# A change to a kernel

A Trainium2 kernel in raw Bass. Each change is traced through the code before it is run; then its result is given, and at the end why.

## The inputs

From the reference program:

~~~python
D_MODEL = 1024
BATCH = 1
SEQ = 512
DEPTH = 1
D_MIX = D_MODEL
HEAD_DIM = 64
RWKV_WIDTH = D_MIX // 2
SB_WIDTH = D_MIX - RWKV_WIDTH
RWKV_HEADS = RWKV_WIDTH // HEAD_DIM
SB_HEADS = SB_WIDTH // HEAD_DIM
DECAY_LORA = 64
ICLR_LORA = 64
SHIFT_COLS = 3 * RWKV_WIDTH + DECAY_LORA + ICLR_LORA
RWKV_COLS = SHIFT_COLS + RWKV_WIDTH
SB_COLS = 4 * SB_WIDTH
IN_COLS = RWKV_COLS + SB_COLS
Q_BLOCK = 128
NORM_EPS = 1e-6
GN_EPS = 64e-5
N_MIXERS = 4
CHUNK = 64
CONV_K = 5
PLE_DIM = 256
GDN_QK_HEADS = 8
GDN_V_HEADS = 16
GDN_HEAD_DIM = 128
GDN_KEY_WIDTH = GDN_QK_HEADS * GDN_HEAD_DIM
GDN_VAL_WIDTH = GDN_V_HEADS * GDN_HEAD_DIM
GDN_CONV_CH = 2 * GDN_KEY_WIDTH + GDN_VAL_WIDTH
GDN_IN = GDN_CONV_CH + GDN_VAL_WIDTH + 4 * GDN_V_HEADS
M2_D_INNER = 2 * D_MODEL
M2_HEAD_DIM = 64
M2_HEADS = M2_D_INNER // M2_HEAD_DIM
M2_GROUPS = 4
M2_HEADS_PER_GROUP = M2_HEADS // M2_GROUPS
M2_STATE = 128
M2_CONV_CH = M2_D_INNER + 2 * M2_GROUPS * M2_STATE
HG_EXPAND = 128
GLA_HEADS = 4
def setup_inputs(seed=0):
    out = dict(first_inputs(seed))
    for name, value in second_inputs(seed + 1).items():
        if name != "x":
            out[name + "_2"] = value
    return out
def setup_inputs(seed=0):
    import zlib
    import numpy as np
    out = dict(_drawn_inputs(seed))
    spreads = {}
    factors = {'decay_w2': 3.48,
     'k_k': 6.434,
     'k_a': 4.229,
     'rwkv_ln_w': 4.797,
     'rwkv_ln_b': 7.968,
     'sb_norm_g': 4.571,
     'gdn_norm_w_2': 5.218,
     'moe_b_group_2': 140.477,
     'moe_b_router_2': 18.805}
    for name, (base, spread) in spreads.items():
        noise = np.random.default_rng([zlib.crc32(name.encode()), seed]).standard_normal(out[name].shape)
        drawn = base * np.exp(spread * noise) if base else spread * noise
        out[name] = jnp.asarray(drawn.astype(out[name].dtype))
    for name, factor in factors.items():
        out[name] = (out[name] * factor).astype(out[name].dtype)
    return out
~~~

## The kernel

This version passes the check below. Parts that the changes do not touch are left out, as marked.

~~~python
from contextlib import ExitStack
import math
import numpy as np
import concourse.bass as bass
from concourse import mybir
F32 = mybir.dt.float32
BF16 = mybir.dt.bfloat16
U8 = mybir.dt.uint8
U32 = mybir.dt.uint32
I32 = mybir.dt.int32
ALU = mybir.AluOpType
ACT = mybir.ActivationFunctionType
X_AXIS = mybir.AxisListType.X
P = 128
SEQ, D = 512, 1024
NT = SEQ // P
ND = D // P
HD = 64
# ... lines 19 to 25 left out
QKH, VH = 8, 16
# ... lines 27 to 31 left out
LEVELS = 7
CLAMP = 80.0
LNCLAMP = 44.0
class Steps:
    def __init__(self, book, sem, name, unit=1):
        self.names = book.setdefault(name, {})
        self.sem, self.unit, self.k, self.i = sem, unit, 0, None
        self.per = self.names.get("per iteration")
        self.owed = 0
    def step(self, name=None):
        self.k += 1
        if name is not None:
            self.names[name] = self.k
        n, self.owed = 1 + self.owed, 0
        return self.sem, self.unit * n
# ... lines 47 to 57 left out
    def at(self, name, i=None):
        if "steps" in self.names or "per iteration" in self.names:
            return self.sem, self.value(self.names[name], i)
        return self.sem, self.value(self.names.get(name, 1), i)
# ... lines 62 to 71 left out
    def begin(self, i):
        self.k, self.i = 0, i
# ... lines 74 to 79 left out
def build(nc, a, out, book):
# ... lines 81 to 83 left out
    def sem(name):
        return ctx.enter_context(nc.semaphore(name))
    def steps(name, unit=1):
# ... lines 87 to 91 left out
    ident = sb("ident", [P, P])
# ... lines 93 to 109 left out
    ps = ctx.enter_context(nc.psum_tensor("ps", [P, 8, 512], F32))
# ... lines 111 to 139 left out
    def rows(name):
# ... lines 141 to 184 left out
        for name, at, n in PARAMS:
# ... lines 186 to 204 left out
        act.activation(rstd, rstd, ACT.Exp, scale=-0.5).then_inc(*su_act.step("rstd"))
# ... lines 206 to 238 left out
        for lv in range(LEVELS - 1):
# ... lines 240 to 407 left out
        t, h, mm = bank // 2, bank % 2, None
# ... lines 409 to 459 left out
    def _(pe):
# ... lines 461 to 495 left out
        def body(n, last):
# ... lines 497 to 512 left out
            for j in range(2):
                r = slice(j * HD, j * HD + HD)
                mm = pe.matmul(ps[:, 7 - j, :], w2a2[r, :], lora[r, :], start=True, stop=True)
                mm.then_inc(*rw_pe.step("decay a"))
# ... lines 517 to 549 left out
            for c in range(NT):
                cs = slice(c * P, c * P + P)
# ... lines 552 to 559 left out
            for c in range(NT):
                cs = slice(c * P, c * P + P)
# ... lines 562 to 609 left out
            for lv in range(1, LEVELS):
                top, joined = lv == LEVELS - 1, lv == LEVELS - 2
# ... lines 612 to 639 left out
                for h in range(2):
                    pe.wait_ge(*rw_act.at(f"T {h} {lv}" if top else f"V {h} {lv}", n))
# ... lines 642 to 676 left out
            for c in range(NT):
                cs = slice(c * P, c * P + P)
# ... lines 679 to 730 left out
    def _(act):
# ... lines 732 to 735 left out
        S = lo_act
# ... lines 737 to 752 left out
        S = rw_act
        rw_act.credit(act)
        def body(n, last):
# ... lines 756 to 780 left out
            act.activation(kk, kk, ACT.Exp, scale=-0.5, bias=lnshift[:, 0:1]).then_inc(*rw_act.step("kk rsqrt"))
# ... lines 782 to 835 left out
            act.wait_ge(*rw_dve.at("silu g", n))
# ... lines 837 to 860 left out
    def _(pool):
# ... lines 862 to 865 left out
        S = lo_pool
# ... lines 867 to 873 left out
        pool.tensor_copy(mask_by[:], ident[:]).then_inc(*lo_pool.step())
# ... lines 875 to 879 left out
        S = rw_pool
# ... lines 881 to 898 left out
    def _(dve):
# ... lines 900 to 905 left out
        S = lo_dve
# ... lines 907 to 917 left out
        dve.wait_ge(*lo_pe.at("gate rows"))
# ... lines 919 to 921 left out
        S = rw_dve
        rw_dve.credit(dve)
        def body(n, last):
# ... lines 925 to 928 left out
            dve.wait_ge(*rw_pe.at("decay a", n))
# ... lines 930 to 954 left out
            for c in range(NT):
                cs = slice(c * P, c * P + P)
                dve.tensor_tensor_scan(gsum[:, cs], ones[:], sig[:, 0, cs], 0.0, ALU.mult, ALU.add).then_inc(*rw_dve.step())
# ... lines 958 to 965 left out
            dve.wait_ge(*rw_act.at("kk rsqrt", n))
# ... lines 967 to 1003 left out
            dve.wait_ge(*rw_act.at("sigmoid g", n))
            link(dve.tensor_tensor(sg, sg, gpair, ALU.mult), "silu g")
            for lv in range(1, LEVELS):
# ... lines 1007 to 1021 left out
                if lv == 2:
                    dve.wait_ge(*rw_act.at("sb sigmoid", n))
# ... lines 1024 to 1065 left out
    o1_g = sem("out1_g_in")
    @runs("sync")
    def _(sp):
        after(sp, STICK)
        sp.dma_start(grow, flat("final_g").to_broadcast([P, D])).then_inc(o1_g, 16)
# ... lines 1071 to 1146 left out
    cv = take(4, SEQ)
# ... lines 1148 to 1150 left out
    ktok, vtb = take(NT, P), take(NT, 4, P)
# ... lines 1152 to 1154 left out
    XD = take(4, SEQ)
    attnT = take(NT, 4, P)
    oacc = take(NT, 2, P)
    QUANT = 7
    pre = take(QUANT, NT, 32)
    pcg = take(QUANT, NT, 4)
# ... lines 1161 to 1191 left out
    LOOPS = QKH - 1
    ab_pe, ab_dve, ab_act, ab_pool = steps("gates_products"), steps("gates_vector"), steps("gates_scalar"), steps("gates_pool")
    ab_in, gd_in, gz_in = sem("gates_in"), steps("gdn_weights_in", 16), steps("gdn_z_weights_in", 16)
    gq0_in, gz0_in = sem("gdn_first_weights_in"), sem("gdn_first_z_weights_in")
    gate_rows = nc.dram_tensor("gate_rows", (HD, SEQ), F32, kind="Internal").ap()
    gr_out, gr_in = sem("gate_rows_out"), steps("gate_rows_in", 16)
# ... lines 1198 to 1200 left out
    first = Stage(steps("first_head_products"), steps("first_head_vector"), steps("first_head_scalar"))
    loop = Stage(steps("heads_products"), steps("heads_vector"), steps("heads_scalar"))
# ... lines 1203 to 1221 left out
    ORDER = (1, 0, 2, 3)
    PLACE = {j: k for k, j in enumerate(ORDER)}
    BASE = 4
# ... lines 1225 to 1230 left out
    def _(sp):
# ... lines 1232 to 1236 left out
        sp.dma_start(alog, flat("gdn_a_log_2").to_broadcast([P, 32])).then_inc(ab_in, 16)
        sp.dma_start(dtb, flat("gdn_dt_bias_2").to_broadcast([P, 32])).then_inc(ab_in, 16)
        sp.dma_start(nw, a["gdn_norm_w_2"].flatten().rearrange("(p a) -> p a", a=1)).then_inc(ab_in, 16)
        sp.dma_start(wz, g_in[:, :, GDN_CONV:GDN_CONV + 2 * P]).then_inc(gz0_in, 16)
        sp.wait_ge(*ab_act.at("rows"))
        sp.dma_start(gate_rows, gcT[0:HD, :]).then_inc(gr_out, 16)
        sp.wait_ge(gr_out, 16)
        for d in range(2):
            rows = gate_rows.flatten().rearrange("(a n) -> a n", a=1)[:, 48 * d * SEQ:(48 * d + 2) * SEQ]
            sp.dma_start(XD[:, 2 * d:2 * d + 2, :].rearrange("p b t -> p (b t)"), rows.to_broadcast([P, 2 * SEQ])).then_inc(gr_in.sem, 16)
        sp.wait_ge(*first.pe.at("projected"))
        for dst, c0, each in qkv_cols:
# ... lines 1249 to 1254 stand in the diff
                rows = gate_rows.flatten().rearrange("(a n) -> a n", a=1)[:, at]
                sp.dma_start(XD[:, 2 * d:2 * d + 2, :].rearrange("p b t -> p (b t)"), rows.to_broadcast([P, 2 * SEQ])).then_inc(*gr_in.step("in"))
        with sp.Fori(0, LOOPS - 1) as i:
# ... lines 1258 to 1276 stand in the diff
        def gates():
            gate_columns(pe, NT - 1).then_inc(*ab_pe.step("ab"))
        def gate_sums():
# ... lines 1280 to 1288 left out
            mm.then_inc(*ab_pe.step("rows"))
            ab_pe.close()
        def project(s, j, half):
            k0 = PLACE[j]
            if half == 0:
                if k0 == 0:
                    pe.wait_ge(gq0_in, 48)
                if k0 == 1 and s.ago:
                    pe.wait_ge(*gd_in.at("in", s.ago.i))
                    pe.wait_ge(*s.ago.act.at(f"T 1 {LEVELS - 1}", s.ago.i))
                if k0 == 2 and not s.ago:
                    pe.wait_ge(*s.dve.at(f"conv {ORDER[0]}", s.i))
                if k0 == 2 and s.ago:
                    pe.wait_ge(*s.ago.dve.at(f"T 1 {LEVELS - 1}", s.ago.i))
                if k0 == 3:
                    pe.wait_ge(*s.dve.at(f"conv {ORDER[1]}", s.i))
            for k in range(4 * half, 4 * half + 4):
                mm = pe.matmul(ps[:, bank_of(s, j), :], wg[:, k, j * P:(j + 1) * P], hT[:, k, :], start=(k == 0), stop=(k == ND - 1))
            if half:
                mm.then_inc(*s.pe.step("projected" if k0 == 3 else f"proj {j}"))
        def next_k(s, ks):
            if s.i == LOOPS - 1:
                if ks[-1] == ND - 1:
                    s.pe.skip("next k")
                return
            if ks[0] == 0:
                pe.wait_ge(*gd_in.at("in", -1 if s.i is None else s.i))
                pe.wait_ge(*s.dve.at("qk masked", s.i))
            j = ORDER[0]
            for k in ks:
                mm = pe.matmul(ps[:, 6, :], wg[:, k, j * P:(j + 1) * P], hT[:, k, :], start=(k == 0), stop=(k == ND - 1))
            if ks[-1] == ND - 1:
                mm.then_inc(*s.pe.step("next k"))
        def z_part(s, t, ks=range(ND)):
            if t == 0 and ks[0] == 0:
                pe.wait_ge(*(gz_in.at("in", s.ago.i) if s.ago else (gz0_in, 16)))
                pe.wait_ge(*s.act.at("norm ln 0", s.i))
                pe.wait_ge(*s.act.at("norm ln 1", s.i))
            if t == 2 and ks[0] == 0 and s.ago:
                pe.wait_ge(*s.dve.at(f"o {NT - 1}", s.i))
            for k in ks:
                mm = pe.matmul(ps[:, 4 if t < 2 else 1, 256 * (t % 2):256 * (t % 2) + 256], hT[:, k, t * P:(t + 1) * P],
                               wz[:, k, :], start=(k == 0), stop=(k == ND - 1))
            if t % 2 and ks[-1] == ND - 1:
# ... lines 1333 to 1338 stand in the diff
                mm = pe.matmul(ps[:, 0, 256 * d:256 * d + 256], qkc[:, 1, cs], fl(St[:, 2 * d:2 * d + 2, :]), start=True, stop=True)
            mm.then_inc(*s.pe.step(f"kS {st}"))
            for d in range(2):
                cs = slice(cc[d] * P, cc[d] * P + P)
                mm = pe.matmul(ps[:, 2, 256 * d:256 * d + 256], qkc[:, 0, cs], fl(St[:, 2 * d:2 * d + 2, :]), start=True, stop=True)
            mm.then_inc(*s.pe.step(f"qS {st}"))
        def solved(s, st):
# ... lines 1346 to 1352 stand in the diff
                pe.wait_ge(*s.dve.at(f"R {st}", s.i))
            for b in range(4):
                rhs = vtb[:, cc[b // 2], b, :] if st == 0 else Rr[:, b, :]
                mm = pe.matmul(ps[:, 0, b * P:(b + 1) * P], TTg[:, b // 2, 2 * cc[b // 2] + b % 2, :], rhs, start=True, stop=True)
            mm.then_inc(*s.pe.step(f"v' {st}"))
        def state_update(s, st):
            cc = blocks(st)
            pe.wait_ge(*s.dve.at(f"v'd {st}", s.i))
            if st:
                pe.wait_ge(*s.act.at(f"qS {st}", s.i))
            for d in range(2):
                mm = pe.matmul(ps[:, 2, 256 * d:256 * d + 256], ktok[:, cc[d], :], fl(vnd[:, 2 * d:2 * d + 2, :]), start=True, stop=True)
            mm.then_inc(*s.pe.step(f"dS {st}"))
        def attended(s, st):
            cc = blocks(st)
            pe.wait_ge(*s.act.at(f"v' {st}", s.i))
# ... lines 1369 to 1375 stand in the diff
        def norm(s, j):
            pe.wait_ge(*s.act.at(f"square {j}", s.i))
            if s.ago and s.i != 0:
                pe.wait_ge(*s.act.at(f"ago y {PLACE[j]}", s.i))
            if not s.ago:
                pe.wait_ge(*ab_act.at("rows"))
            pe.matmul(ps[:, 3 + PLACE[j], :], ones[:], ctmp[j], start=True, stop=True).then_inc(*s.pe.step(f"norm {j}"))
        def k_squares(s):
            pe.wait_ge(*s.dve.at("unit 1", s.i))
            if s.ago:
                pe.wait_ge(*s.dve.at("conv 2", s.i))
            for c in range(NT):
                cs = slice(c * P, c * P + P)
                mm = pe.matmul(ps[:, 5, cs], cv[:, 1, cs], cv[:, 1, cs], start=True, stop=True)
            mm.then_inc(*s.pe.step("k k"))
        def k_q_products(s):
            pe.wait_ge(*s.dve.at("unit 0", s.i))
            pe.wait_ge(*s.dve.at("conv 2", s.i))
            for c in range(NT):
                cs = slice(c * P, c * P + P)
                mm = pe.matmul(ps[:, 6, cs], cv[:, 1, cs], cv[:, 0, cs], start=True, stop=True)
            mm.then_inc(*s.pe.step("k q"))
        def v_tokens(s):
            for j in (2, 3):
                pe.wait_ge(*s.dve.at(f"silu {j}", s.i))
            pe.wait_ge(*s.act.at("z raw 1", s.i))
# ... lines 1402 to 1408 stand in the diff
            for c in range(NT):
                cs = slice(c * P, c * P + P)
                mm = pe.transpose(ps[:, 4, cs], cv[:, 1, cs], ident[:])
            mm.then_inc(*s.pe.step("k tokens"))
        def y_columns(s, ago):
# ... lines 1414 to 1419 left out
            for e in range(2):
                for c in range(NT):
                    mm = pe.transpose(ps[:, 3 + e, c * P:(c + 1) * P], oacc[:, c, e, :], ident[:])
                mm.then_inc(*s.pe.step(f"{kind}o^T {e}"))
        def levels(s, scan):
            for lv in range(BASE, LEVELS):
                top, joined = lv == LEVELS - 1, lv == LEVELS - 2
                for st in range(3):
                    if st < 2:
                        g = st
                        pe.wait_ge(*s.dve.at("based" if lv == BASE else f"T {g} {lv - 1}", s.i))
# ... lines 1431 to 1433 left out
                        if top:
# ... lines 1435 to 1443 left out
                        else:
                            for m in range(8):
                                d, k = mat(m, g)
                                for q in HALF:
# ... lines 1448 to 1454 stand in the diff
                                d, k = mat(m, g)
# ... lines 1456 to 1471 stand in the diff
                        if not top:
                            pe.wait_ge(*s.dve.at("based" if lv == BASE else f"turned {g} {lv}", s.i))
                        pe.nop().then_inc(admitted, 1)
                        for m in PAIRED:
# ... lines 1476 to 1479 left out
                            else:
                                for q in (HALF[m // 4],) if top else HALF:
# ... lines 1482 to 1488 stand in the diff
        k_, q_, v0, v1 = ORDER
        s = first
        gates()
        project(s, k_, 0)
        project(s, k_, 1)
        for j in (q_, v0):
            project(s, j, 0)
            project(s, j, 1)
        gate_sums()
        norm(s, k_)
        norm(s, q_)
        project(s, v1, 0)
        k_squares(s)
        project(s, v1, 1)
        k_q_products(s)
        z_part(s, 0)
        z_part(s, 1)
        z_part(s, 2)
        k_tokens(s)
        z_part(s, 3)
# ... lines 1509 to 1511 left out
        loop.pe.credit(pe)
        for i in range(LOOPS):
            s = turn_of(i)
            s.pe.begin(i)
# ... lines 1516 to 1544 stand in the diff
            z_part(s, 3)
            levels(s, True)
# ... lines 1547 to 1550 left out
        solved(s, 0)
        first_part(pe, 6, 2, 3)
        y_columns(s, True)
        state_update(s, 0)
        attended(s, 0)
        state_products(s, 1)
        first_part(pe, 6, 3, 4)
        solved(s, 1)
# ... lines 1559 to 1579 left out
    def _(act):
        def link(ins, S, name=None):
# ... lines 1582 to 1584 left out
        S = ab_act
# ... lines 1586 to 1595 left out
        def gate_sums():
            act.wait_ge(*ab_pe.at("rows"))
            for d in range(2):
                r = slice(32 * d, 32 * d + 32)
                act.activation(gcT[r, :], ps[r, 2 + d, :], ACT.Copy).then_inc(*S.step("rows"))
# ... lines 1601 to 1604 left out
        def centre(s, j):
            if s.ago and PLACE[j] == 0:
                act.wait_ge(*s.ago.pe.at("next k", s.ago.i))
            else:
                act.wait_ge(*s.pe.at("projected" if PLACE[j] == 3 else f"proj {j}", s.i))
            act.wait_ge(*s.dve.at("taps", s.i))
            act.activation(cv[:, j, :], ps[:, bank_of(s, j), :], ACT.Copy, scale=taps[:, TAPS // 2, j:j + 1])\
               .then_inc(*s.act.step(f"centre {j}"))
        def sigmoid(s, j):
            act.wait_ge(*s.dve.at(f"clamped {j}", s.i))
            link(act.activation(ctmp[j], ctmp[j], ACT.Exp, scale=-1.0), s.act)
            link(act.activation(ctmp[j], ctmp[j], ACT.Ln, bias=1.0), s.act)
            act.activation(ctmp[j], ctmp[j], ACT.Exp, scale=-1.0).then_inc(*s.act.step(f"sigmoid {j}"))
        def square(s, j):
            act.wait_ge(*s.dve.at(f"silu {j}", s.i))
            act.activation(ctmp[j], cv[:, j, :], ACT.Square).then_inc(*s.act.step(f"square {j}"))
        def rsqrt(s, j):
            act.wait_ge(*s.pe.at(f"norm {j}", s.i))
            link(act.activation(ctmp[j], ps[:, 3 + PLACE[j], :], ACT.Ln, bias=neps[:, 0:1]), s.act, f"norm ln {j}")
            act.activation(ctmp[j], ctmp[j], ACT.Exp, scale=-0.5).then_inc(*s.act.step(f"rsqrt {j}"))
        def decay(s, c):
            if c == 0:
                act.wait_ge(*(gr_in.at("in", s.i) if s.ago else (gr_in.sem, 32)))
                act.wait_ge(*s.dve.at("columns", s.i))
            at = XD[:, :, c * P:c * P + P]
            for b in range(4):
                act.activation(at[:, b, :], at[:, b, :], ACT.Abs, bias=pcg[:, 0, c, b:b + 1]).then_inc(*s.act.step(f"abs {c}"))
            act.wait_ge(*s.act.last())
            act.activation(at, at, ACT.Exp, scale=-1.0).then_inc(*s.act.step(f"D {c}"))
        def keep_v(s, st):
            act.wait_ge(*s.pe.at(f"v' {st}", s.i))
            if st < NT - 1:
                act.wait_ge(*s.dve.at(f"v'd {st}", s.i))
            act.activation(fl(vn), ps[:, 0, :], ACT.Copy).then_inc(*s.act.step(f"v' {st}"))
        def scaled_q(s, st):
            cc = blocks(st)
            act.wait_ge(*s.pe.at(f"qS {st}", s.i))
            act.wait_ge(*s.dve.at(f"o {st - 1}", s.i))
            for b in range(4):
                act.activation(qs[:, b, :], ps[:, 2, b * P:(b + 1) * P], ACT.Copy, scale=pcg[:, 3, cc[b // 2], b:b + 1])\
                   .then_inc(*s.act.step(f"qS {st}"))
# ... lines 1646 to 1654 left out
                               T16[:, 0:256].rearrange("p (c r) -> p c r", c=16), ACT.Copy,
                               scale=lane[:, 9 + 2 * q:10 + 2 * q]).then_inc(*s.act.step(f"spread {q}"))
# ... lines 1657 to 1664 stand in the diff
                for q in HALF:
                    act.activation(TTg[q, :, 4 * g:4 * g + 4, q], TTgc[q, :, 4 * g:4 * g + 4, :], ACT.Copy).then_inc(*s.act.step("T placed"))
        def keep_z(s, half):
            act.wait_ge(*s.pe.at(("z half", "z")[half], s.i))
            if half == 0 and s.ago:
                act.wait_ge(*s.dve.at("silu z", s.i))
            act.activation(zr[:, 2 * half:2 * half + 2, :].rearrange("p t c -> p (t c)"), ps[:, (4, 1)[half], :], ACT.Copy)\
               .then_inc(*s.act.step(f"z raw {half}"))
        def sigmoid_z(s, k):
# ... lines 1674 to 1676 left out
            else:
                act.activation(zg, zg, ACT.Exp, scale=-1.0).then_inc(*s.act.step("sigmoid z" if k else "z exp"))
# ... lines 1679 to 1692 left out
        def levels(s, scan):
            act.wait_ge(*s.dve.at("unit 0", s.i))
            if scan:
                act.wait_ge(*s.pe.at(f"qS {NT - 1}", s.i))
            act.activation(qkc, cv[:, 0:2, :], ACT.Copy).then_inc(*s.act.step("q k"))
            keep_z(s, 0)
            if scan:
                o_square(s)
            spread_T(s)
            act.wait_ge(*s.pe.at("k tokens", s.i))
            act.activation(ktok.rearrange("p c t -> p (c t)"), ps[:, 4, :], ACT.Copy).then_inc(*s.act.step("k tokens"))
            keep_z(s, 1)
            for lv in range(BASE, LEVELS):
                for g in range(2):
                    act.wait_ge(*s.pe.at(f"V {g} {lv}", s.i))
                    act.activation(Vgc[:, g, :, :].rearrange("p m t -> p (m t)"), ps[:, 3 * g, :], ACT.Copy).then_inc(*s.act.step(f"V {g} {lv}"))
                    if lv == LEVELS - 1:
                        act.wait_ge(*s.pe.at(f"Tt {g} {lv}", s.i))
                        act.activation(Tgc[:, :, 4 * g:4 * g + 4, :], ps[:, (4, 7)[g], :].rearrange("p (d m t) -> p d m t", d=2, m=4), ACT.Copy)\
# ... lines 1712 to 1722 stand in the diff
        sigmoid(s, k_)
        gates()
        square(s, k_)
        centre(s, q_)
        sigmoid(s, q_)
        centre(s, v0)
        square(s, q_)
        gate_sums()
        rsqrt(s, k_)
        rsqrt(s, q_)
        for c in range(2):
            decay(s, c)
        sigmoid(s, v0)
        for c in range(2, NT):
            decay(s, c)
        for d in range(2):
            compact(s, d)
        centre(s, v1)
        levels(s, False)
        s.act.close()
        act.wait_ge(*s.act.end())
        loop.act.credit(act)
# ... lines 1745 to 1779 stand in the diff
        keep_v(s, 0)
        for e in range(2):
# ... lines 1782 to 1784 left out
        scaled_q(s, 1)
        sigmoid_z(s, 2)
        keep_v(s, 1)
        scaled_q(s, 2)
        keep_v(s, 2)
        scaled_q(s, 3)
        keep_v(s, 3)
# ... lines 1792 to 1808 left out
    def _(dve):
        def link(ins, S, name=None):
# ... lines 1811 to 1813 left out
        S = ab_dve
# ... lines 1815 to 1835 left out
        def gate_sums():
# ... lines 1837 to 1841 left out
            dve.wait_ge(*ab_pe.at("rows"))
# ... lines 1843 to 1847 left out
        def taps_of(s):
            if s.ago:
                dve.wait_ge(*s.dve.last())
# ... lines 1851 to 1856 stand in the diff
        def scan_columns(s, scan):
            if scan:
                dve.wait_ge(*s.act.at(f"qS {NT - 1}", s.i))
            src = pre[:, 3:7, :, :].rearrange("p q t (d h) -> p (q t d) h", d=2)[:, :, next_head(s, 2)]
            dve.tensor_scalar(pcg[:, 3:7, :, :].rearrange("p q t (d e) -> p (q t d) e", d=2), src, 1.0, None, ALU.mult)\
               .then_inc(*s.dve.step("scan columns"))
        def convolve(s, j):
            raw = ps[:, bank_of(s, j), :]
            dve.wait_ge(*s.act.at(f"centre {j}", s.i))
            for w in (1, 3, 0, 4):
                off = w - TAPS // 2
                to = slice(max(0, -off), SEQ - max(0, off))
                of = slice(max(0, off), SEQ - max(0, -off))
                link(dve.scalar_tensor_tensor(out=cv[:, j, to], in0=raw[:, of], scalar=taps[:, w, j:j + 1], in1=cv[:, j, to],
                                              op0=ALU.mult, op1=ALU.add), s.dve, f"conv {j}" if w == TAPS - 1 else None)
            dve.tensor_scalar(ctmp[j], cv[:, j, :], -LNCLAMP, None, ALU.max).then_inc(*s.dve.step(f"clamped {j}"))
        def silu(s, j):
            dve.wait_ge(*s.act.at(f"sigmoid {j}", s.i))
            dve.tensor_tensor(cv[:, j, :], cv[:, j, :], ctmp[j], ALU.mult).then_inc(*s.dve.step(f"silu {j}"))
        def unit(s, j):
            dve.wait_ge(*s.act.at(f"rsqrt {j}", s.i))
            dve.scalar_tensor_tensor(out=cv[:, j, :], in0=cv[:, j, :], scalar=(P ** -0.5, 1.0)[j], in1=ctmp[j],
                                     op0=ALU.mult, op1=ALU.mult).then_inc(*s.dve.step(f"unit {j}"))
        def masked_qk(s):
            dve.wait_ge(*s.pe.at("k q", s.i))
            for d, m in ((0, LE), (1, GE)):
                dve.tensor_tensor(qkm[:, :, d, :], ps[:, 6, :].rearrange("p (c t) -> p c t", c=NT), repeat(m[:], NT), ALU.mult)\
                   .then_inc(*s.dve.step("qk masked"))
        def triangle(s, d):
            dve.wait_ge(*s.pe.at("k k", s.i))
            for c in range(NT):
                dve.wait_ge(*s.act.at(f"D {c}", s.i))
                for e in range(2):
                    b = 2 * d + e
                    dve.scalar_tensor_tensor(out=Nn[:, d, 2 * c + e, :], in0=XD[:, b, c * P:c * P + P], scalar=pcg[:, 2, c, b:b + 1],
                                             in1=ps[:, 5, c * P:(c + 1) * P], op0=ALU.mult, op1=ALU.mult).then_inc(*s.dve.step(f"N {d}"))
# ... lines 1893 to 1898 stand in the diff
        def decayed_v(s, st):
            cc = blocks(st)
            dve.wait_ge(*s.pe.at(f"v' {st}", s.i))
            for d in range(2):
                dve.tensor_tensor(vnd[:, 2 * d:2 * d + 2, :], ps[:, 0, 256 * d:256 * d + 256].rearrange("p (e t) -> p e t", e=2),
                                  bcast(pcg[:, 5, cc[d], 2 * d:2 * d + 2], P), ALU.mult).then_inc(*s.dve.step(f"v'd {st}"))
# ... lines 1905 to 1913 left out
        def output(s, st):
            cc = blocks(st)
            dve.wait_ge(*s.pe.at(f"o {st}", s.i))
            if st:
                dve.wait_ge(*s.act.at(f"qS {st}", s.i))
            elif s.i != 0:
                dve.wait_ge(*s.pe.at("ago o^T 1", s.i))
            for d in range(2):
                o, pso, q = oacc[:, cc[d], :, :], ps[:, 1, 256 * d:256 * d + 256].rearrange("p (e t) -> p e t", e=2), qs[:, 2 * d:2 * d + 2, :]
                if st == 0:
                    dve.tensor_copy(o, pso).then_inc(*s.dve.step("o 0"))
                elif st < NT // 2:
                    dve.tensor_tensor(o, pso, q, ALU.add).then_inc(*s.dve.step(f"o {st}"))
                else:
                    link(dve.tensor_tensor(ob[:, 2 * d:2 * d + 2, :], pso, q, ALU.add), s.dve)
                    dve.tensor_tensor(o, o, ob[:, 2 * d:2 * d + 2, :], ALU.add).then_inc(*s.dve.step(f"o {st}"))
# ... lines 1930 to 1942 left out
        def silu_z(s):
            dve.wait_ge(*s.act.at("sigmoid z", s.i))
            dve.tensor_tensor(zg, zg, zr, ALU.mult).then_inc(*s.dve.step("silu z"))
        def gate_ago(s):
# ... lines 1947 to 1951 left out
            dve.wait_ge(*s.ago.dve.at("silu z", s.ago.i))
# ... lines 1953 to 1955 left out
        def o_gated(s):
            dve.wait_ge(*s.dve.at("o normed", s.i))
            dve.wait_ge(*s.dve.at("silu z", s.i))
            dve.tensor_tensor(flat8, flat8, zg.rearrange("p c (e t) -> p (c e) t", e=2), ALU.mult).then_inc(*s.dve.step("gated"))
        def attention(s, c, of):
            dve.wait_ge(*of.act.at(f"D {c}", of.i))
            dve.wait_ge(*of.dve.at("qk masked", of.i))
            for d in range(2):
                dve.tensor_tensor(attnT[:, c, 2 * d:2 * d + 2, :], XD[:, 2 * d:2 * d + 2, c * P:c * P + P],
                                  repeat(qkm[:, c, d, :], 2), ALU.mult).then_inc(*s.dve.step(f"attention {c}"))
        def masked(lv):
            return quad[:, lv, 0:4:2, :].unsqueeze(2).to_broadcast([P, 2, 4, HD])
        def tiles4(ap):
            return ap.rearrange("p (d b t) -> p d b t", d=2, b=4)
        def put_blocks(s, g, lv):
# ... lines 1971 to 1973 left out
            if lv < LEVELS - 2:
                dve.wait_ge(*s.dve.at(f"T {g} {lv}", s.i))
# ... lines 1976 to 1982 stand in the diff
            link(dve.transpose(lanes.rearrange("p c h r -> p (c h r)"), Vall[:, 0:512]), s.dve)
# ... lines 1984 to 1989 stand in the diff
            link(dve.tensor_copy(t4[:, :, 0:2, 2:4], n4[:, :, 0:2, 2:4]), s.dve)
            link(dve.tensor_tensor(few, n4[:, :, 1, 2:4], t4[:, :, 0, 1:2].to_broadcast([P, 4, 2]), ALU.mult), s.dve)
            link(dve.tensor_tensor(t4[:, :, 0, 2:4], t4[:, :, 0, 2:4], few, ALU.add), s.dve)
            link(dve.tensor_tensor(few, t4[:, :, 0:2, 2], t4[:, :, 2, 3:4].to_broadcast([P, 4, 2]), ALU.mult), s.dve)
            link(dve.tensor_tensor(t4[:, :, 0:2, 3], t4[:, :, 0:2, 3], few, ALU.add), s.dve)
            for n in (2, 1):
# ... lines 1996 to 2000 left out
                for b in range(n):
                    of = nn[:, b, low, high].rearrange("p k r -> p r k").unsqueeze(1).to_broadcast([P, h, h, h])
# ... lines 2003 to 2022 left out
            for d, (to, of) in enumerate(((TTgc, Tgc), (Tgc, TTgc))):
                dve.transpose(to[:, d, :, :].rearrange("p m t -> p (m t)"), of[:, d, :, :].rearrange("p m t -> p (m t)")).then_inc(*s.dve.step("based"))
# ... lines 2025 to 2046 stand in the diff
        silu(s, k_)
        gate_arguments()
        gate_logs()
        convolve(s, q_)
        silu(s, q_)
        gate_sums()
        columns(s)
        unit(s, k_)
        convolve(s, v0)
        unit(s, q_)
        gate_factors()
        dve.wait_ge(*ab_pool.end())
# ... lines 2059 to 2064 stand in the diff
        s.dve.close()
        dve.wait_ge(*s.dve.end())
        loop.dve.credit(dve)
        for i in range(LOOPS):
# ... lines 2069 to 2113 stand in the diff
        decayed_v(s, 1)
        state(s, 1)
        silu_z(s)
        output(s, 1)
        residual(s, 2)
        decayed_v(s, 2)
        state(s, 2)
        output(s, 2)
        residual(s, 3)
        output(s, 3)
# ... lines 2124 to 2143 left out
    gmax, gsum4, v1, v2, dd, wa, wb = [take(NT) for _ in range(7)]
    pick = take(2, NT, NEXP)
    both = take(NT, NEXP)
# ... lines 2147 to 2182 left out
    o2_in = [sem(f"out2_weights_in{s}") for s in range(3)]
    ln_in, rt_in, x2_out, p_in = sem("layernorm_in"), sem("router_in"), sem("x2_rows_out"), sem("p_in")
# ... lines 2185 to 2187 left out
    fixed_in = [[sem(f"fixed_{n}_in{b}") for b in range(2)] for n in KINDS]
    fin_p_in = sem("last_projection_in")
# ... lines 2190 to 2201 left out
    def layernorm(dve, act_steps, S, t, which, name, eps, halves, parts=1):
# ... lines 2203 to 2225 left out
    def _(sp):
# ... lines 2227 to 2233 left out
        sp.wait_ge(*loop.pe.at("projected", LOOPS - 1))
        for c in range(4):
            if c == 0:
                sp.wait_ge(*gd_in.at("in", LOOPS - 2))
            if c == 1:
                after(sp, GDN)
                sp.wait_ge(*gz_in.at("in", LOOPS - 2))
# ... lines 2241 to 2243 left out
        for w in range(2):
            for dst, name in ((lng, "ln_g_2"), (lnb, "ln_b_2")):
                sp.dma_start(dst[:, w, :], flat(name)[:, w * D:(w + 1) * D].to_broadcast([P, D])).then_inc(ln_in, 16)
# ... lines 2247 to 2267 left out
    def _(pe):
# ... lines 2269 to 2339 left out
        for k in range(2):
            pe.wait_ge(*o2_dve.at(f"fixed rows {k}"))
# ... lines 2342 to 2351 left out
    def _(act):
# ... lines 2353 to 2379 left out
        act.wait_ge(*o2_dve.at("v2 - v1"))
# ... lines 2381 to 2383 left out
    def _(pool):
# ... lines 2385 to 2388 left out
        for at, base, step in ((64, 0, 24), (0, 8, 24), (32, 16, 24), (96, 96, 8)):
            pool.iota(slot_rank[:, at:at + 32].rearrange("p (e j) -> p e j", j=4), [[1, 8], [step, 4]], base=base, channel_multiplier=0,
                      allow_small_or_imprecise_dtypes=True).then_inc(*o2_pool.step())
        for at, base in ((0, 0), (32, 8)):
# ... lines 2393 to 2400 left out
        pool.memset(xg, 0.0).then_inc(*o2_pool.step("token rows zeroed"))
# ... lines 2402 to 2405 left out
    ex_g = [sem(f"experts_tokens_in{b}") for b in range(2)]
    ex_y = [sem(f"experts_rows_out{b}") for b in range(2)]
    fixed_g = [sem(f"fixed_tokens_in{b}") for b in range(2)]
# ... lines 2409 to 2412 left out
        S = of_tile("dve", i)
# ... lines 2414 to 2417 left out
    def hidden(dve, b, i):
        S = of_tile("dve", i)
        dve.wait_ge(*of_tile("act", i).at(f"sigmoid {b}", i))
# ... lines 2421 to 2425 left out
        S = of_tile("dve", i)
# ... lines 2427 to 2432 left out
    def _(dve):
# ... lines 2434 to 2494 left out
        for k in range(2):
            js = slice(NT * k, NT * k + NT)
            dve.tensor_tensor(rows_a[:, js, :], repeat(slot_fixed, NT), bcast(rkf[:, js], FSLOTS), ALU.is_equal)\
               .then_inc(*o2_dve.step(f"fixed rows {k}"))
# ... lines 2499 to 2506 left out
        for lane in range(2):
            dve.tensor_scalar(idxf[FSLOTS * lane:FSLOTS * lane + FSLOTS, :], ps[0:FSLOTS, 6, lane:FIXED:2], float(NOROW), None, ALU.add)\
               .then_inc(*o2_dve.step("fixed tokens"))
# ... lines 2510 to 2556 left out
        link(dve.tensor_tensor(Bk, Bk, bcast(tok8, NTAB), ALU.mult), "rows")
# ... lines 2558 to 2569 left out
        link(dve.tensor_scalar(idxu[:], ps[:, 7, 0:NTAB], float(NOROW), None, ALU.add), "tokens")
# ... lines 2571 to 2576 left out
        S = ex["dve"]
# ... lines 2578 to 2612 left out
    def _(pool):
        def column(dst, src, S, made=None):
# ... lines 2615 to 2630 left out
        S = ex0["pool"]
        pool.wait_ge(*o2_dve.at("fixed tokens"))
# ... lines 2633 to 2635 left out
        pool.wait_ge(*o2_dve.at("tokens"))
        pool.wait_ge(fixed_g[0], 16)
        pool.wait_ge(*ex0["pe"].at("first xg^T"))
# ... lines 2639 to 2646 left out
        S = ex["pool"]
# ... lines 2648 to 2659 left out
    def _(pe):
# ... lines 2661 to 2684 left out
        S = ex0["pe"]
        pe.wait_ge(fixed_g[0], 16)
        turn(0, S.step("first xg^T half")).then_inc(*S.step("first xg^T"))
        for b in range(2):
            o = 1 - b
            pe.wait_ge(*ex0["act"].at("xg^T 1" if b else "first xg^T"))
# ... lines 2691 to 2702 left out
            if b == 0:
                pe.wait_ge(*o2_dve.at("rows"))
# ... lines 2705 to 2710 left out
        S = ex["pe"]
# ... lines 2712 to 2731 left out
    def _(act):
# ... lines 2733 to 2735 left out
        def sigmoid(b, S, name):
            for func, kw in ((ACT.Exp, dict(scale=-1.0)), (ACT.Ln, dict(bias=1.0)), (ACT.Exp, dict(scale=-1.0))):
                act.activation(gh[:, b, :], gh[:, b, :], func, **kw).then_inc(*S.step(name))
                act.wait_ge(*S.last())
# ... lines 2740 to 2747 left out
        for c in range(2):
            act.wait_ge(*ex0["pe"].at("first xg^T" if c else "first xg^T half"))
            act.activation(xgT[:, 0, 4 * c:4 * c + 4, :].rearrange("p k t -> p (k t)"), ps[:, c, :], ACT.Copy).then_inc(*ex0["act"].step("first xg^T"))
# ... lines 2751 to 2756 left out
        S = ex["act"]
# ... lines 2758 to 2763 left out
    co_in = [[sem(f"combine_in{t}_{k}") for k in range(2)] for t in range(NT)]
# ... lines 2765 to 2770 left out
    fin_in = [sem(f"last_weights_in{h}") for h in range(2)]
    PARTS = [(t, 0, D) for t in range(NT - 1)] + [(NT - 1, 512 * h, 512) for h in range(2)]
    @runs("gpsimd")
    def _(pool):
# ... lines 2775 to 2780 left out
        pool.tensor_tensor(spare2[:, 2:3], ones[:, 0:1], ones[:, 0:1], ALU.mult).then_inc(*co_pool.step("rows out"))
        co_pool.close()
    @runs("sync")
    def _(sp):
# ... lines 2785 to 2788 left out
        sp.wait_ge(*co_pool.at("rows out"))
# ... lines 2790 to 2939 left out
def compose(nc, names, shapes, dtypes):
    args = {n: nc.dram_tensor(f"in_{n}_dram", s, d, kind="ExternalInput").ap() for n, s, d in zip(names, shapes, dtypes)}
    return args, nc.dram_tensor("out_0_dram", (1, SEQ, D), F32, kind="ExternalOutput").ap()
# ... lines 2943 to 2962 left out
~~~

## The check

Each version is built for the chip and then run in the instruction-level simulator with its race detector on. The run must end, and the outputs must be finite and agree with the reference within bounds. A version can fail by a data race, a semaphore race, a deadlock, NaN or inf, wrong values, a read of memory that it has not written, or a refusal by the build. The simulator fills memory that was never written with NaN and refuses most reads of bytes that still belong to an earlier tile.

## Change 1, to the kernel above

~~~diff
--- before.py
+++ after.py
@@ -1249,6 +1249,10 @@
             sp.dma_start(wg[:, :, dst:dst + each], g_in[:, :, c0 + each:c0 + 2 * each]).then_inc(gd_in.sem, 16)
         sp.wait_ge(*first.pe.at("z"))
         sp.dma_start(wz, g_in[:, :, GDN_CONV + 2 * P:GDN_CONV + 4 * P]).then_inc(gz_in.sem, 16)
+        sp.wait_ge(*first.dve.at("attention 2"))
+        for d in range(2):
+            rows = gate_rows.flatten().rearrange("(a n) -> a n", a=1)[:, (48 * d + 2) * SEQ:(48 * d + 4) * SEQ]
+            sp.dma_start(XD[:, 2 * d:2 * d + 2, :].rearrange("p b t -> p (b t)"), rows.to_broadcast([P, 2 * SEQ])).then_inc(gr_in.sem, 16)
         def gate_sums_in(n):
             for d in range(2):
                 at = slice((48 * d + 2 * n) * SEQ, (48 * d + 2 * n + 2) * SEQ) if isinstance(n, int) else bass.ds(n * 2 * SEQ + 48 * SEQ * d, 2 * SEQ)
@@ -1258,19 +1262,16 @@
             gd_in.begin(i)
             gz_in.begin(i)
             gr_in.begin(i)
-            sp.wait_ge(*loop.dve.at("attention 2", i))
-            gate_sums_in(i + 1)
             sp.wait_ge(*loop.pe.at("projected", i))
             for dst, c0, each in qkv_cols:
                 sp.dma_start(wg[:, :, dst:dst + each], g_in[:, :, bass.ds(i * each + (c0 + 2 * each), each)]).then_inc(*gd_in.step("in"))
             sp.wait_ge(*loop.pe.at("z", i))
             sp.dma_start(wz, g_in[:, :, bass.ds(i * 2 * P + (GDN_CONV + 4 * P), 2 * P)]).then_inc(*gz_in.step("in"))
+            sp.wait_ge(*loop.dve.at("attention 2", i))
+            gate_sums_in(i + 2)
             gd_in.close()
             gz_in.close()
             gr_in.close()
-        gr_in.begin(LOOPS - 1)
-        sp.wait_ge(*loop.dve.at("attention 2", LOOPS - 1))
-        gate_sums_in(LOOPS)
     @runs("tensor")
     def _(pe):
         after(pe, OUT1)
@@ -1333,6 +1334,7 @@
                 mm.then_inc(*s.pe.step("z half" if t == 1 else "z"))
         def state_products(s, st):
             pe.wait_ge(*s.dve.at(f"S {st}", s.i))
+            pe.wait_ge(*s.act.at(f"v' {st - 1}", s.i))
             cc = blocks(st)
             for d in range(2):
                 cs = slice(cc[d] * P, cc[d] * P + P)
@@ -1346,7 +1348,7 @@
             cc = blocks(st)
             if st == 0:
                 pe.wait_ge(*s.ago.dve.at(f"T 1 {LEVELS - 1}", s.ago.i))
-                pe.wait_ge(*s.ago.act.at("v tokens", s.ago.i))
+                pe.wait_ge(*s.ago.act.at("v tokens 3", s.ago.i))
                 pe.wait_ge(*s.ago.act.at("k tokens", s.ago.i))
                 pe.wait_ge(*s.ago.act.at("T placed", s.ago.i))
             else:
@@ -1369,7 +1371,7 @@
             if st:
                 pe.wait_ge(*s.dve.at(f"o {st - 1}", s.i))
             if st == 1:
-                pe.wait_ge(*s.dve.at("attention 2", s.i))
+                pe.wait_ge(*s.ago.dve.at("attention 2", s.ago.i))
             for b in range(4):
                 mm = pe.matmul(ps[:, 1, b * P:(b + 1) * P], attnT[:, cc[b // 2], b, :], vn[:, b, :], start=True, stop=True)
             mm.then_inc(*s.pe.step(f"o {st}"))
@@ -1402,7 +1404,7 @@
             for c in range(NT):
                 cs = slice(c * P, c * P + P)
                 for e in range(2):
-                    mm = pe.transpose(ps[:, (7, 1)[c // 2], 256 * (c % 2) + P * e:256 * (c % 2) + P * e + P], cv[:, 2 + e, cs], ident[:])
+                    mm = pe.transpose(ps[:, (7, 1, 1, 7)[c], 256 * (c // 2) + P * e:256 * (c // 2) + P * e + P], cv[:, 2 + e, cs], ident[:])
             mm.then_inc(*s.pe.step("v tokens"))
         def k_tokens(s):
             pe.wait_ge(*s.act.at("z raw 0", s.i))
@@ -1448,7 +1450,7 @@
                                     mm = pe.matmul(small(3 * g, m)[q, :], Nn[q, d, k, q], TTgc[q, d, k, :], start=True, stop=True)
                         mm.then_inc(*s.pe.step(f"V {g} {lv}"))
                         if top:
-                            pe.wait_ge(*s.act.at(("k tokens", "v tokens")[g], s.i))
+                            pe.wait_ge(*s.act.at(("k tokens", "v tokens 3")[g], s.i))
                             pe.nop().then_inc(admitted, 1)
                             for m in PAIRED:
                                 q = HALF[m // 4]
@@ -1456,16 +1458,13 @@
                                 mm = pe.matmul(small((4, 7)[g], m)[q, :], TTgc[q, d, k, :], ident[q, q], start=True, stop=True)
                             mm.then_inc(*s.pe.step(f"Tt {g} {lv}"))
                     if st == 0 and joined:
-                        next_k(s, range(3, 4))
-                    if st == 1 and top:
-                        next_k(s, range(5, 6))
+                        v_tokens(s)
+                    if st < 2 and top:
+                        next_k(s, range(4 + st, 5 + st))
                     if st:
                         g = st - 1
                         if joined:
-                            if g == 0:
-                                next_k(s, range(4, 5))
-                            else:
-                                v_tokens(s)
+                            next_k(s, range(2 + g, 3 + g))
                         pe.wait_ge(*s.act.at(f"T {g} {lv}" if top else f"V {g} {lv}", s.i))
                         if scan and lv == BASE and g == 0:
                             pe.wait_ge(*s.act.at(f"qS {NT - 1}", s.i))
@@ -1482,7 +1481,7 @@
                                     mm = pe.matmul(small(3 * g + 2, m)[q, :], Tgc[q, d, k, :], Vgc[q, g, m, :], start=True, stop=True)
                         mm.then_inc(*s.pe.step(f"T {g} {lv}"))
                 if lv == BASE:
-                    next_k(s, range(0, 3))
+                    next_k(s, range(0, 2))
             next_k(s, range(6, ND))
             if s.i == LOOPS - 1:
                 s.pe.settle(pe)
@@ -1516,29 +1515,30 @@
             project(s, q_, 0)
             solved(s, 0)
             project(s, q_, 1)
+            state_update(s, 0)
             y_columns(s, True)
-            state_update(s, 0)
-            project(s, v0, 0)
             attended(s, 0)
             state_products(s, 1)
+            project(s, v0, 0)
+            solved(s, 1)
             project(s, v0, 1)
-            solved(s, 1)
-            project(s, v1, 0)
             state_update(s, 1)
             norm(s, k_)
             attended(s, 1)
             state_products(s, 2)
-            project(s, v1, 1)
+            norm(s, q_)
+            project(s, v1, 0)
             solved(s, 2)
-            norm(s, q_)
             k_squares(s)
             state_update(s, 2)
+            project(s, v1, 1)
+            state_products(s, 3)
             attended(s, 2)
-            state_products(s, 3)
             k_q_products(s)
             solved(s, 3)
-            z_part(s, 0)
+            z_part(s, 0, range(4))
             attended(s, 3)
+            z_part(s, 0, range(4, ND))
             z_part(s, 1)
             z_part(s, 2)
             k_tokens(s)
@@ -1657,8 +1657,8 @@
         def keep_v_tokens(s, c, d):
             act.wait_ge(*s.pe.at("v tokens", s.i))
             for b in (2 * d, 2 * d + 1):
-                at = 256 * (c % 2) + P * (b % 2)
-                act.activation(vtb[:, c, b, :], ps[:, (7, 1)[c // 2], at:at + P], ACT.Copy, scale=pcg[:, 1, c, b:b + 1]).then_inc(*s.act.step("v tokens"))
+                at = 256 * (c // 2) + P * (b % 2)
+                act.activation(vtb[:, c, b, :], ps[:, (7, 1, 1, 7)[c], at:at + P], ACT.Copy, scale=pcg[:, 1, c, b:b + 1]).then_inc(*s.act.step(f"v tokens {c}"))
         def place_T(s):
             for g in range(2):
                 act.wait_ge(*s.dve.at(f"T {g} {LEVELS - 2}", s.i))
@@ -1712,11 +1712,15 @@
                            .then_inc(*s.act.step(f"T {g} {lv}"))
                     if g == 1 and lv == BASE:
                         sigmoid(s, 3)
-                    for k in {(5, 1): (0, 1, 2, 3, 4, 5, 6, 7)}.get((lv, g), ()):
-                        keep_v_tokens(s, k // 2, k % 2)
-                    if g == 1 and lv == BASE and scan:
+                    if lv == BASE + 1:
+                        for d in range(2):
+                            keep_v_tokens(s, 3 * g, d)
+                    if g == 1 and lv == BASE + 1 and scan:
                         o_rsqrt(s)
             place_T(s)
+            for c in (1, 2):
+                for d in range(2):
+                    keep_v_tokens(s, c, d)
         k_, q_, v0, v1 = ORDER
         s = first
         centre(s, k_)
@@ -1745,35 +1749,35 @@
         for i in range(LOOPS):
             s = turn_of(i)
             s.act.begin(i)
+            centre(s, k_)
             keep_v(s, 0)
             sigmoid_z(s, 0)
-            centre(s, k_)
+            centre(s, q_)
+            sigmoid(s, k_)
             for e in range(2):
                 keep_y(s, e, True)
             sigmoid_z(s, 1)
-            sigmoid(s, k_)
+            sigmoid(s, q_)
             scaled_q(s, 1)
             square(s, k_)
             sigmoid_z(s, 2)
-            centre(s, q_)
             keep_v(s, 1)
             decay(s, 0)
-            sigmoid(s, q_)
+            square(s, q_)
             centre(s, v0)
-            square(s, q_)
             rsqrt(s, k_)
+            decay(s, 1)
             scaled_q(s, 2)
-            decay(s, 1)
+            rsqrt(s, q_)
             sigmoid(s, v0)
+            decay(s, 2)
+            decay(s, 3)
             keep_v(s, 2)
             centre(s, v1)
-            rsqrt(s, q_)
-            decay(s, 2)
-            decay(s, 3)
-            scaled_q(s, 3)
-            keep_v(s, 3)
             for d in range(2):
                 compact(s, d)
+            keep_v(s, 3)
+            scaled_q(s, 3)
             levels(s, True)
             s.act.close()
         s = last
@@ -1851,6 +1855,8 @@
             src = tapsof.rearrange("p n w j -> p n (w j)")[:, next_head(s, 1), :].rearrange("p a c -> p (a c)")
             link(dve.tensor_scalar(taps.rearrange("p w j -> p (w j)"), src, 1.0, None, ALU.mult), s.dve, "taps")
         def columns(s):
+            if s.ago:
+                dve.wait_ge(*s.ago.act.at("v tokens 2", s.ago.i))
             two = next_head(s, 2)
             src = pre[:, 0:3, :, :].rearrange("p q t (d h) -> p (q t d) h", d=2)[:, :, two]
             link(dve.tensor_scalar(pcg[:, 0:3, :, :].rearrange("p q t (d e) -> p (q t d) e", d=2), src, 1.0, None, ALU.mult), s.dve, "columns")
@@ -1893,6 +1899,8 @@
         def residual(s, st):
             cc = blocks(st)
             dve.wait_ge(*s.pe.at(f"kS {st}", s.i))
+            if st == 1:
+                dve.wait_ge(*s.ago.act.at("v tokens 2", s.ago.i))
             for b in range(4):
                 dve.scalar_tensor_tensor(out=Rr[:, b, :], in0=ps[:, 0, b * P:(b + 1) * P], scalar=pcg[:, 4, cc[b // 2], b:b + 1],
                                          in1=vtb[:, cc[b // 2], b, :], op0=ALU.mult, op1=ALU.add).then_inc(*s.dve.step(f"R {st}"))
@@ -1976,7 +1984,7 @@
                 dve.transpose(Tgc[:, :, mine, :].rearrange("p d m t -> p d (m t)"), TTgc[:, :, mine, :].rearrange("p d m t -> p d (m t)"))\
                    .then_inc(*s.dve.step(f"turned {g} {lv + 1}"))
         k_, q_, v0, v1 = ORDER
-        def base_blocks(s):
+        def base_rows(s):
             dve.wait_ge(*s.act.at("compact 1", s.i))
             link(dve.transpose(diag[:, 8:16, :, :], upper), s.dve)
             dve.wait_ge(*s.act.at("compact 0", s.i))
@@ -1984,6 +1992,7 @@
             own = N16[:, 0:256].rearrange("p (c r) -> p c r", c=16)
             link(dve.tensor_scalar(own, lanes[:, :, 0, :], lane[:, 12:13], None, ALU.mult), s.dve)
             link(dve.scalar_tensor_tensor(out=own, in0=lanes[:, :, 1, :], scalar=lane[:, 13:14], in1=own, op0=ALU.mult, op1=ALU.add), s.dve)
+        def base_blocks(s):
             dve.tensor_copy(T16[:, 1:240:34], N16[:, 1:240:34]).then_inc(*s.dve.step())
             n4, t4 = sub16(N16, 4), sub16(T16, 4)
             few = V16[:, 0:8].rearrange("p (b j) -> p b j", b=4)
@@ -2025,22 +2034,24 @@
         def levels(s, scan):
             convolve(s, v1)
             scan_columns(s, scan)
-            attention(s, 0, s)
             for lv in range(BASE, LEVELS):
                 for g in range(2):
                     dve.wait_ge(*s.pe.at(f"T {g} {lv}", s.i))
                     if lv < LEVELS - 1:
                         put_blocks(s, g, lv)
+                        if lv == BASE and g == 0:
+                            silu(s, v1)
                         continue
                     for d in range(2):
                         q = HALF[d]
                         dve.tensor_copy(TTg[q, d, 4 * g:4 * g + 4, HALF[1 - d]], tiles4(ps[:, 3 * g + 2, :])[q, d, :, :]).then_inc(*s.dve.step(f"T {g} {lv}"))
                 if lv == BASE:
-                    silu(s, v1)
                     if scan:
                         o_mean(s)
+                    attention(s, 0, s)
                 if lv == BASE + 1:
-                    attention(s, NT - 1, s)
+                    for c in (3, 1, 2):
+                        attention(s, c, s)
         s = first
         taps_of(s)
         convolve(s, k_)
@@ -2059,6 +2070,7 @@
         for d in range(2):
             triangle(s, d)
         silu(s, v0)
+        base_rows(s)
         base_blocks(s)
         masked_qk(s)
         levels(s, False)
@@ -2069,45 +2081,42 @@
             s = turn_of(i)
             s.dve.begin(i)
             taps_of(s)
-            columns(s)
             gate_ago(s)
             z_clamped(s)
+            columns(s)
             decayed_v(s, 0)
-            for c in (1, 2):
-                attention(s, c, s.ago)
+            convolve(s, k_)
             state(s, 0)
-            convolve(s, k_)
+            convolve(s, q_)
+            residual(s, 1)
             output(s, 0)
-            residual(s, 1)
             silu(s, k_)
             decayed_v(s, 1)
-            convolve(s, q_)
+            silu(s, q_)
+            silu_z(s)
             state(s, 1)
-            silu_z(s)
-            silu(s, q_)
             output(s, 1)
+            convolve(s, v0)
             residual(s, 2)
-            convolve(s, v0)
+            unit(s, k_)
             decayed_v(s, 2)
-            unit(s, k_)
+            unit(s, q_)
             silu(s, v0)
             state(s, 2)
-            unit(s, q_)
-            output(s, 2)
-            residual(s, 3)
             for d in range(2):
                 triangle(s, d)
-            masked_qk(s)
+            residual(s, 3)
+            output(s, 2)
+            base_rows(s)
             output(s, 3)
             base_blocks(s)
+            masked_qk(s)
             levels(s, True)
             s.dve.close()
         s = last
         gate_ago(s)
         z_clamped(s)
         decayed_v(s, 0)
-        for c in (1, 2):
-            attention(s, c, s.ago)
         state(s, 0)
         output(s, 0)
         residual(s, 1)
~~~

### Trace

1. The hunks, in order.
 - SP: a pre-loop load of gate rows n=1 into `XD`; the loop's load becomes `gate_sums_in(i + 2)` at the end of the trip; the tail load is gone.
 - PE: `state_products` gains a wait on `v' {st-1}`. `solved` waits `v tokens 3`. `attended(1)` waits on the earlier stage's `attention 2`.
 - PE: `v_tokens` lays its blocks out over banks 7,1,1,7. `Tt 1` waits `v tokens 3`. `v_tokens` and the `next_k` slices move, and the loop body is reordered with `z_part(0)` split.
 - ACT: names `v tokens {c}`, blocks 1 and 2 copied after `place_T`; `o_rsqrt` later; loop body reordered.
 - DVE: new waits in `columns` and `residual(1)`; `base_rows` split off; `silu(v1)` earlier; all four attentions within their own stage; body reordered.

2. Gate-row counts. The use of `gd_in.at("in", -1)` for the 48 pre-loop units fits a value of unit × (per × (i+1) + k). For `gr_in`, per=2, so "in" at i is 32(i+2). SP now issues n=0 and n=1 before the loop (64), then n=i+2 in trips 0..5. Trip 0's `decay` wants 64, meaning n=0 and 1. Trip 3 wants 160, meaning n=0..4. Trip 6 wants 256, meaning n=0..7, and 2+6 loads give 256. The last row is 48+16=64, equal to `HD`. The counts close.

3. Can a load overwrite `XD` too early? Each load after n=0 waits for `attention 2`. DVE runs attention 0 after level 4 and `for c in (3, 1, 2)` after level 5, so attention 2 is the last reader; triangles and decays precede it. `first.decay` waits for 32, and the n=1 load cannot start until after that stage's attention. The semaphore has no ambiguous wait here. SP reaches attention last in its trip, and nothing before that attention needs a later SP load.

4. `attnT`. Stage s writes block 0 only after `output(s, 3)` waited on `o 3`, so all reads by `attended` are over. `attended(0)` reads blocks 0 and 3 of the earlier stage; its wait on ACT `v' 0` passes through DVE `v'd 0`, later on the queue than those attentions. `attended(1)` waits on the earlier stage's `attention 2`, written in `first` and in every loop trip. Closed for the last stage too, whose own attention calls are gone.

5. Value tokens. c=0 lies in bank 7 at 0, c=3 in bank 7 at 256, c=1 in bank 1 at 0, c=2 in bank 1 at 256; both the writer and the reader use `256 * (c // 2)`. ACT copies c=0 and c=3 in level 5, c=1 and c=2 after `place_T`.
 - Bank 7 is next written by `Tt 1 6`, behind `v tokens 3`.
 - Bank 1 is next written by the following `attended(0)`, behind `v' 0`, which ACT posts after `v tokens 2`.
 - `solved(0)` uses blocks 0 and 3, which `v tokens 3` covers. `residual(1)` uses blocks 1 and 2 and has its wait. `columns` overwrites `pcg[:, 1]` only after `v tokens 2`.
 - Before `v_tokens` writes, `silu 3` covers the convolution of v1, and `z raw 1` covers bank 1.

6. Can `v_tokens` at level 5, st 0, deadlock? It needs `silu 3`. DVE runs that after `put_blocks(0, 4)` and needs ACT `sigmoid 3`, which follows `V 1 4`. PE issued V 1 4 before T 0 4. No cycle.

7. `next_k` slices: 0-1 after level 4; 2 and 3 in level 5 (st 1, 2); 4 and 5 in level 6 (st 0, 1); then 6-7. Eight slices, ascending, once each. Bank 6 is used by nothing else in the levels (0,2,3,5 and 4,7,1), and the first slice waits for `qk masked`.

8. Loop body, walked for a cycle.
 - PE `v' 0`, then `proj 0`; DVE `v'd 0`; PE `dS 0`; DVE S 1 precedes `convolve(q_)`, so kS 1 can run. ACT `centre(q_)` waits only on proj 0 and `taps`.
 - DVE R 1, then `output(0)` (o 0 and o^T 1 are both issued by PE before kS 1). ACT `scaled_q(1)` needs o 0. Fine.
 - `silu_z` needs the third sigmoid, behind `square(k_)`, which needs `silu 1`, earlier on DVE. PE dS 1 needs qS 1 and v'd 1, both before that.
 - ACT `keep_v(1)` gives o 1; `centre(v0)` gives conv 2; R 2 gives v' 2; unit 1 gives k k; v'd 2 and qS 2 give dS 2.
 - ACT decay 2 and 3, `keep_v(2)` and k k release kS 3 and the triangles. R 3 precedes `output(2)`, whose o 2 PE issues before v' 3. Compacts need only N. `base_rows` needs the compacts; `output(3)` needs o 3 and qS 3, both behind o 2, which DVE posts before `base_rows`. No cycle.

9. Shared buffers under that order.
 - Bank 0: kS st now follows act v' st-1, with v'd st-1 implied through S st. kS 3 precedes `attended(2)`, which reads `vn`, not bank 0.
 - `vn`: is it overwritten before `attended(2)` reads it? keep_v(3) waits v' 3, and PE issues attended(2) ahead of solved(3); the Trainium skill's TensorE page states matmuls complete in program order. Closed.
 - Bank 2: each dS after dS 0 waits qS st; each qS waits S st, the reader of dS.
 - `qs`: scaled_q(3) waits o 2. `Rr`: residual(3) follows v'd 2, hence v' 2.
 - Bank 1: each attended waits the previous o.

10. Projection banks. The waits indicate q and v1 in bank 7, v0 in bank 5 and k in bank 6. k_squares, between the halves of v1, uses bank 5 after conv 2. `first` already separates those halves with k_squares. The split z accumulation holds bank 4 while `attended(3)` uses bank 1; the Trainium skill's PSUM page confines a start flag's clearing to its own bank. z waits for both norm logs, readers of banks 3 and 4.

11. Moves that rest on hidden allocation: `compact` now precedes `keep_v(3)`, and `base_rows` precedes `output(3)`. Whether `diag`, `upper`, `Vall` or `lanes` share bytes with `vn`, `qs` or `Rr` is left out, as are the waits in `gate_ago` and `y_columns`. `ctmp[0]` and `ctmp[1]` were already live together before, so the earlier q clamp harms neither.

12. Forecast: no printed line leaves a cycle, a stale read or an uncovered bank. The riskiest new access is the late copy of blocks 1 and 2 from bank 1 into `vtb`; it is closed by the `v tokens 2` waits in `columns` and `residual`, and by `attended(0)` waiting on `v' 0`. The remaining doubt is a hidden alias under `compact` or `base_rows`, which would be a data race. A pass is expected.

Verdict before the run: it passes the check (chance of passing: 77 in 100).

### Result

The version passed the check. It also gave the right result on a Trainium2 chip.

## Why change 1 passed

A near version failed with a data race:

~~~text
PsumBankConflict: PSUM bank conflict (core 0): PE WRITE(ps) and the earlier Activation READ(ps) both use PSUM bank 0, partitions 0-31, and nothing orders them: the earlier instruction is Activation instruction #474 and engine PE is only synchronized with Activation instructions through #463.
Prior Instruction I-10216 : ACT Activation wait:S[heads_vector]>=187 out=[dt.float32@arena_set+11776:[[20480, 128], [1, 512]]] in=[dt.float32@ps_set:[[4096, 128], [1, 512]], 0, 1, 0] func=ActivationFunctionType.Copy  update:S[heads_scalar]++1
[cut]
~~~

From that version to this one:

~~~diff
--- before.py
+++ after.py
@@ -1335,4 +1335,5 @@
         def state_products(s, st):
             pe.wait_ge(*s.dve.at(f"S {st}", s.i))
+            pe.wait_ge(*s.act.at(f"v' {st - 1}", s.i))
             cc = blocks(st)
             for d in range(2):
~~~

The tightest place is PSUM bank 0. `solved(s, 2)` leaves v' there, and two engines read it. DVE reads it in `decayed_v`. ACT reads it in `keep_v`: `act.activation(fl(vn), ps[:, 0, :], ACT.Copy)`. `state_products(s, 3)` then overwrites the bank with kS 3.

In the old order `attended(s, 2)` came before `state_products(s, 3)`, and its `pe.wait_ge(*s.act.at(f"v' {st}", s.i))` protected the ACT read. The change puts `state_products(s, 3)` first. The wait on `S 3` follows the DVE read, but nothing in that chain follows the ACT copy.

The added `pe.wait_ge(*s.act.at(f"v' {st - 1}", s.i))` orders it. For st 1 and 2, `attended(s, st - 1)` still runs earlier, so only st 3 needs the new line.

The near version differs by that line alone. Its message names a PE write and an earlier ACT Copy of 512 columns in bank 0, with PE synchronized only through #463 and the read at #474. That read is likely `keep_v(s, 2)` and the write likely kS 3, since the message names neither step.

The deciding rule is in the message and on the Trainium skill's PSUM page: two engines' accesses to one bank and quadrant must be ordered.

The trace in hindsight. The forecast was right. Step 9 decided it: "kS st now follows act v' st-1, with v'd st-1 implied through S st". It also saw that kS 3 now precedes `attended(2)`, though it did not say that st 3 is the only case needing the new wait. The gate-row counts recompute to 64, 160 and 256, and the eight `next_k` slices each occur once. Step 10 inferred banks from waits because `bank_of` is left out. Step 11 rested on left-out allocation. The pass shows no fault from such an alias in the simulator, and the chip run gave the right result.

To carry over. When a reorder moves a PSUM write ahead of a step that used to come first, list the waits that step performed and check that each other engine's read of the bank is still ordered before the write.
